# A change to a kernel

A Trainium2 kernel in raw Bass. Each change is traced through the code before it is run; then its result is given, and at the end why.

## The inputs

From the reference program:

~~~python
D_MODEL = 1024
BATCH = 1
SEQ = 256
DEPTH = 1
GRID_W = 64
CTX_LEN = 256
N_MIXERS = 2
CONV_WIDTH = 3
GLA_HEADS = 4
GLA_DK_TOT = D_MODEL // 2
GLA_DV_TOT = D_MODEL
GLA_DK = GLA_DK_TOT // GLA_HEADS
GLA_DV = GLA_DV_TOT // GLA_HEADS
GLA_GATE_RANK = 16
GLA_TAU = 16.0
GLA_CHUNK = 64
D_FF = -(-8 * D_MODEL // (3 * 256)) * 256
N_ADA = 6
EPS = 1e-6
DEPTH_2 = 2
D_FF_2 = 2816
N_NORMS = 6
HEAD_DIM = 64
CONV_CH = 512
CONV_K = 31
SWA_HQ = 8
SWA_HKV = 2
SWA_G = SWA_HQ // SWA_HKV
WINDOW = 128
BLK = 128
FOX_H = 16
AB_IN = 2 * CONV_CH + SWA_HQ * HEAD_DIM + 2 * SWA_HKV * HEAD_DIM
AB_OUT = CONV_CH + SWA_HQ * HEAD_DIM
FOX_IN = 3 * FOX_H * HEAD_DIM + FOX_H
FOX_OUT = FOX_H * HEAD_DIM
NEG = -1e30
_drawn_inputs = setup_inputs
def setup_inputs(seed=0):
    out = dict(first_inputs(seed))
    for name, value in second_inputs(seed + 1).items():
        if name != "x":
            out[name + "_2"] = value
    return out
def setup_inputs(seed=0):
    import zlib
    import numpy as np
    out = dict(_drawn_inputs(seed))
    spreads = {}
    factors = {'norm1_g': 3.016, 'norm2_g': 6.493, 'conv_ln_b_2': 2.976}
    for name, (base, spread) in spreads.items():
        noise = np.random.default_rng([zlib.crc32(name.encode()), seed]).standard_normal(out[name].shape)
        drawn = base * np.exp(spread * noise) if base else spread * noise
        out[name] = __import__('jax').numpy.asarray(drawn.astype(out[name].dtype))
    for name, factor in factors.items():
        out[name] = (out[name] * factor).astype(out[name].dtype)
    return out
~~~

## The kernel

This version passes the check below. Parts that the changes do not touch are left out, as marked.

~~~python
from contextlib import ExitStack
import concourse.bass as bass
from concourse import mybir
ALU = mybir.AluOpType
ACT = mybir.ActivationFunctionType
F32 = mybir.dt.float32
F32R = mybir.dt.float32r
AX_X = mybir.AxisListType.X
P = 128
SEQ = 256
TOKT = SEQ // P
D = 1024
KT = D // P
EPS = 1e-6
NEG = -1e30
SLOT = 2048
NSLOT = 3
FF = 2816
FCH = 256
NCH = FF // FCH
FFN_UNITS = 3 * NCH
# ... lines 22 to 31 left out
FOX_H = 16
GRID_W = 64
AB_IN = 1792
CONV, FFN0, FFN1, AB, FFN2, FFN3, FOX, FFN4 = range(8)
UNITS = {CONV: 16, AB: 11, FOX: 16}
BASE = {}
_n = ADA_FIRST
for _s in range(8):
# ... lines 40 to 55 stand in the diff
    ada_w = w["ada_w"].rearrange("l (kt p) n -> p (l kt) n", p=P)
# ... lines 57 to 67 left out
        layer, half = {FFN1: (0, 0), FFN2: (0, 1), FFN3: (1, 0), FFN4: (1, 1)}[s]
# ... lines 69 to 73 left out
    PRE_ROW = {FFN1: (0, 0), AB: (0, 2), FFN2: (0, 4), FFN3: (1, 0), FOX: (1, 2), FFN4: (1, 4)}
    POST_ROW = {FFN1: (0, 1), AB: (0, 3), FFN2: (0, 5), FFN3: (1, 1), FOX: (1, 3), FFN4: (1, 5)}
    with ExitStack() as ctx:
        def sb(name, shape, dt=F32):
            return ctx.enter_context(nc.sbuf_tensor(name, shape, dt))
        def sem(name):
            return ctx.enter_context(nc.semaphore(name))
        ps = ctx.enter_context(nc.psum_tensor("ps", [P, 8, 512], F32))
        raw = sb("raw", [P, NSLOT, SLOT])
        w_hi = sb("w_hi", [P, NSLOT, SLOT], F32R)
        w_lo = sb("w_lo", [P, NSLOT, SLOT], F32R)
        x = sb("x_sb", [P, TOKT, D])
        tmp = sb("tmp", [P, TOKT, D])
        xn = sb("xn", [P, TOKT, D])
        xT_hi = sb("xT_hi", [P, KT, SEQ], F32R)
        xT_lo = sb("xT_lo", [P, KT, SEQ], F32R)
        yT_hi = sb("yT_hi", [P, KT, SEQ], F32R)
        yT_lo = sb("yT_lo", [P, KT, SEQ], F32R)
        sil = sb("sil", [P, TOKT, FCH])
        hid = sb("hid", [P, TOKT, FCH])
        hT_hi = sb("hT_hi", [P, 2, SEQ], F32R)
        hT_lo = sb("hT_lo", [P, 2, SEQ], F32R)
        rows = sb("rows", [P, 4, D])
        ident = sb("ident", [P, P])
        ones = sb("ones", [P, P])
        upper = sb("upper", [P, P])
        par_rows = sb("par_rows", [P, 2, P])
        par = sb("par", [P, N_PAR])
        cw31 = sb("cw31", [P, N_CW31])
        cond = sb("cond", [P, KT])
        eps = sb("eps", [P, 1])
        warm = sb("warm", [P, 24])
        stat = sb("stat", [P, 3, 32])
# ... lines 107 to 110 left out
        zf_hi = sb("zf_hi", [P, KT, FOX_H], F32R)
        zf_lo = sb("zf_lo", [P, KT, FOX_H], F32R)
# ... lines 113 to 152 left out
        hi_ready = sem("hi_ready")
        raw_done = sem("raw_done")
        w_used = sem("w_used")
        x_landed = sem("x_landed")
        par_landed = sem("par_landed")
# ... lines 158 to 171 left out
        ada_row_v = sem("ada_row_v")
# ... lines 173 to 181 stand in the diff
        xn_done = sem("xn_done")
        xT_ps = sem("xT_ps")
        xT_hi_ok = sem("xT_hi_ok")
        xT_ok = sem("xT_ok")
        rows_landed = sem("rows_landed")
        out_landed = sem("out_landed")
        up_tok0 = sem("up_tok0")
        sil_done = sem("sil_done")
        hid_done = sem("hid_done")
        hT_ps = sem("hT_ps")
        hT_hi_ok = sem("hT_hi_ok")
        hT_ok = sem("hT_ok")
# ... lines 194 to 220 left out
        zf_ok = sem("zf_ok")
        zf_v = sem("zf_v")
        zf_a = sem("zf_a")
        zf_p = sem("zf_p")
# ... lines 225 to 230 left out
        def slot_of(n):
            return n % NSLOT
        def weight_count(n):
            return n - ADA_FIRST + 1
        def y_unit(b):
            return BASE[b] + UNITS.get(b, FFN_UNITS) - 1
# ... lines 237 to 240 left out
        def _(sp):
# ... lines 242 to 251 left out
            def pair_rows(n, wd, k):
                dst = raw[:, slot_of(n), :].rearrange("p (k c) -> p k c", k=2)
                return [(dst[:, i:i + 1, :], wd[:, bass.ds(k + i, 1), :]) for i in range(2)]
            def up_unit(n, gate, up, k0, c0):
# ... lines 256 to 266 stand in the diff
                n = BASE[s]
                load(n, 0, up_unit(n, gate, up, 0, 0))
# ... lines 269 to 275 left out
            sp.dma_start(par_rows[C_COND:C_COND + 8, 0, :], w["c"].rearrange("b (r q) -> (b r) q", q=P)).then_inc(par_landed, 16)
            sp.dma_start(par_rows[C_CONVW:C_CONVW + 24, 0, :], w["conv_w"].rearrange("l k (r q) -> (l k r) q", q=P)).then_inc(par_landed, 16)
# ... lines 278 to 283 stand in the diff
            for n in range(ADA_FIRST):
                load(n, 0, [(raw[:, slot_of(n), h * D:(h + 1) * D], ada_w[:, n, h * D:(h + 1) * D]) for h in range(2)])
                if n == 0:
                    sp.dma_start(x[:, :, :], x_d).then_inc(x_landed, 16)
# ... lines 288 to 332 left out
                    n += 1
# ... lines 334 to 342 stand in the diff
                pe.matmul(o, a_hi, b_lo, start=first, stop=False, skip_group_check=True)
                pe.matmul(o, a_hi, b_hi, start=False, stop=False, skip_group_check=True)
                return pe.matmul(o, a_lo, b_hi, start=False, stop=last, skip_group_check=True)
            def unit(n, j=0):
                pe.wait_ge(raw_done, n + 1 + NSLOT * j)
# ... lines 348 to 360 stand in the diff
                    c = slice(k * 512, (k + 1) * 512)
                    mm = product(ps[:, t, :], xT_hi[:, k0 + k, tok(t)], xT_lo[:, k0 + k, tok(t)], hi[:, c], lo[:, c],
                                 k0 + k == 0, k0 + k == KT - 1)
                return mm
            def turn_hid(s, j):
                for f in range(2):
# ... lines 367 to 375 stand in the diff
                                     hi[:, c], lo[:, c], first and k == 0, last and k == 1)
# ... lines 377 to 388 stand in the diff
                    up_part(n_a, 0, 1, j).then_inc(w_used, 1)
                    turn_hid(s, j_hid)
                    up_part(n_a + 1, 4, 0, j).then_inc(up_tok0, 1)
                    up_part(n_a + 1, 4, 1, j).then_inc(w_used, 1)
                    pe.wait_ge(hT_ok, NCH * f + j_hid + 1)
# ... lines 394 to 407 stand in the diff
                    for k in range(4):
                        for c in range(4):
                            w_k = [v[:, k * 512 + c * P:k * 512 + (c + 1) * P] for v in (hi, lo)]
                            mm = product(ps[:, bank + c // 2, (c % 2) * SEQ:(c % 2 + 1) * SEQ], *w_k,
# ... lines 412 to 417 stand in the diff
                    for t in range(TOKT):
                        for k in range(4):
                            c = slice(k * 512, (k + 1) * 512)
                            mm = product(ps[:, bank + t, :], xT_hi[:, 4 * u + k, tok(t)], xT_lo[:, 4 * u + k, tok(t)],
# ... lines 422 to 427 left out
            def attention(items, first_item, q, k_of, v_of):
# ... lines 429 to 438 left out
                for i in range(items):
# ... lines 440 to 450 left out
                    for g in range(2):
# ... lines 452 to 455 left out
                        pe.matmul(ps[r, o_bank, P:SEQ], v_of(i, g, 0), pT[:, P:2 * P], start=True, stop=False)
# ... lines 457 to 469 stand in the diff
            for m in range(6):
# ... lines 471 to 496 left out
            def mixer_out(s, n, order, waits):
                for i, k0 in enumerate(order):
                    pe.wait_ge(*waits[i])
                    first, last = i == 0, i == len(order) - 1
                    mm = down_part(n + i, yT_hi, yT_lo, k0, 0, first, last)
                    if last:
# ... lines 503 to 518 stand in the diff
                for k in range(KT):
                    product(ps[:, 6, 0:SEQ], hi[:, k * 256:k * 256 + P], lo[:, k * 256:k * 256 + P], xT_hi[:, k, :], xT_lo[:, k, :],
# ... lines 521 to 537 left out
                for t in range(TOKT):
                    pe.wait_ge(ln_out, t + 1)
                    for c in range(CCT):
                        tr = pe.transpose(ps[:, 2 + c // 2, (c % 2) * SEQ + t * P:(c % 2) * SEQ + (t + 1) * P],
                                          ln_y[:, t, tok(c)], ident[:, :])
# ... lines 543 to 562 stand in the diff
                def pairs(first):
                    for i in (first, first + 1):
                        if i >= 2:
                            pe.wait_ge(d_raw, i - 1)
                        for g in range(2):
                            h = 2 * i + g
# ... lines 569 to 575 stand in the diff
                pe.matmul(ps[:, 6, 80:96], ones[:, :], logf[:, 0:16], start=False, stop=True).then_inc(zf_p, 1)
                channel_chunk(n + 2, 2)
# ... lines 578 to 595 left out
                attention(8, 4, q_fox, lambda i: k_fox[:, i, :],
# ... lines 597 to 603 stand in the diff
            warmed = [0]
# ... lines 605 to 608 left out
            def split(n, j=0, wait_used=True):
                v = weight_count(n) - 1
                if n >= TOTAL or n >= limit:
                    return
# ... lines 613 to 669 stand in the diff
            act.activation(par[:, :], ps[:, 6, 0:N_PAR], ACT.Copy).then_inc(par_ready, 1)
            act.activation(cw31[:, :], ps[:, 7, 0:N_CW31], ACT.Copy).then_inc(par_ready, 1)
# ... lines 672 to 684 stand in the diff
                    k = 2 * (r % 4) + i
                    a = act.activation(ada_raw[:, r % ADA_REST_SLOTS, i, :], ada_raw[:, r % ADA_REST_SLOTS, i, :], ACT.Copy,
                                       scale=cond[:, k:k + 1])
# ... lines 688 to 712 left out
            def attention(items, first_item, p, pT, kt0, sink, between):
# ... lines 714 to 726 left out
                for i in range(items):
# ... lines 728 to 731 left out
                    act.activation(pT[:, i % 2, 0, :], ps[:, 4, 0:384], ACT.Copy).then_inc(pT_okA, 1)
                    act.wait_ge(o_ps, item + 1)
# ... lines 734 to 751 stand in the diff
                        act.wait_ge(w_used, weight_count(n + 3))
                        act.activation(sig.rearrange("p a b -> p (a b)"), ps[:, 2:4, :].rearrange("p b n -> p (b n)"),
                                       ACT.Sigmoid).then_inc(evac_a, 1)
# ... lines 755 to 779 left out
                act.activation(yT_hi[:, 0:4, :], ab_y, ACT.Copy).then_inc(yT_hi_ok, 1)
# ... lines 781 to 796 stand in the diff
                act.activation(zf[:, 2, :], zf[:, 1, :], ACT.Exp, scale=-1.0).then_inc(zf_e, 1)
                act.wait_ge(zf_e, 1)
                act.activation(zf[:, 3, :], zf[:, 2, :], ACT.Ln, bias=1.0).then_inc(zf_e, 1)
# ... lines 800 to 832 left out
                attention(8, 4, p_fox, pT_fox, 0, False, lambda i: None)
# ... lines 834 to 844 stand in the diff
            chained = [0]
# ... lines 846 to 849 left out
            def split(n, j=0):
# ... lines 851 to 913 stand in the diff
                dve.wait_ge(landed[slot_of(k)], 32 * (k // NSLOT + 1))
                if k:
                    dve.wait_ge(raw_done, k)
# ... lines 917 to 923 left out
            dve.scalar_tensor_tensor(rows[:, 0, :], ps[:, 2:4, :].rearrange("p b n -> p (b n)"), 1.0, rows[:, 0, :],
# ... lines 925 to 931 stand in the diff
                if k % 2 == 0 and 0 <= m < 6 and m % 3:
                    h = m // 3
                    dve.wait_ge(w_used, weight_count(n + 2 * m + 1))
# ... lines 935 to 965 left out
            dve.scalar_tensor_tensor(rows[:, 0, :], ps[:, 0:2, :].rearrange("p b n -> p (b n)"), 1.0, rows[:, 0, :],
# ... lines 967 to 973 stand in the diff
                    c = 4 * item
# ... lines 975 to 1016 left out
                for i in range(items):
# ... lines 1018 to 1024 left out
                    dve.wait_ge(pT_psd, first_item + i + 1)
                    dve.tensor_copy(pT[:, i % 2, 1, :], ps[:, 5, 0:384]).then_inc(pT_okV, 1)
# ... lines 1027 to 1044 stand in the diff
                    for tp in range(done[0], min(done[0] + count, CONV_K)):
                        for c in range(CCT):
# ... lines 1047 to 1078 left out
                for t in range(TOKT):
                    dve.wait_ge(ln_std, t + 1)
                    link(dve.reciprocal(zf[:, 7, 8 * t + 3:8 * t + 4], zf[:, 7, 8 * t + 2:8 * t + 3]))
                    dve.tensor_scalar(ln_y[:, t, :], ps[:, t, :], zf[:, 7, 8 * t:8 * t + 1], zf[:, 7, 8 * t + 3:8 * t + 4],
                                      ALU.subtract, ALU.mult).then_inc(ln_out, 1)
                dve.wait_ge(yT_hi_ok, 3)
                dve.tensor_tensor(yT_lo[:, 0:4, :], ab_y, yT_hi[:, 0:4, :].bitcast(F32), ALU.subtract).then_inc(yT_ok, 1)
# ... lines 1086 to 1104 stand in the diff
                for t in range(TOKT):
                    o = dve.tensor_tensor(zf[:, 0, t * 16:(t + 1) * 16], ps[:, 6, t * 16:(t + 1) * 16], b_f[:, :], ALU.add)
# ... lines 1107 to 1116 left out
                attention(8, 4, p_fox, fox_bias, None, lambda j: None)
# ... lines 1118 to 1128 stand in the diff
            def link(ins):
# ... lines 1130 to 1150 left out
            for i, section in enumerate(ADA_SECTIONS):
# ... lines 1152 to 1167 left out
                if i == 1:
                    pool.wait_ge(xn_done, 2)
# ... lines 1170 to 1176 stand in the diff
                pool.iota(dist_i[:, 0:P], pattern=[[-1, P]], base=0, channel_multiplier=1)
# ... lines 1178 to 1215 left out
~~~

## The check

Each version is built for the chip and then run in the instruction-level simulator with its race detector on. The run must end, and the outputs must be finite and agree with the reference within bounds. A version can fail by a data race, a semaphore race, a deadlock, NaN or inf, wrong values, a read of memory that it has not written, or a refusal by the build. The simulator fills memory that was never written with NaN and refuses most reads of bytes that still belong to an earlier tile.

## Change 1, to the kernel above

~~~diff
--- before.py
+++ after.py
@@ -40,16 +40,28 @@
     BASE[_s] = _n
     _n += UNITS.get(_s, FFN_UNITS)
 TOTAL = _n
-C_COND, C_CONVW, C_CB, C_LNG, C_LNB = 0, 8, 32, 36, 40
-N_PAR = 44
+C_COND, C_CONVW, C_CB, C_LNG, C_LNB, C_PRE = 0, 8, 32, 36, 40, 44
+N_PAR = C_PRE + 4 * 8
 N_CW31 = CONV_K * CCT
-def post_event(b):
-    return 2 * b
-def pre_event(s):
-    return (0, 1, 3)[s] if s < 3 else 2 * s - 1
+NORMED = (CONV, FFN0, AB, FOX)
+FOLDED = (FFN1, FFN2, FFN3, FFN4)
+def x_count(b, t, h):
+    return 4 * b + 2 * t + h + 1
+def xn_count(s, t):
+    return 2 * NORMED.index(s) + t + 1
+def x_event(s):
+    return s if s < 2 else s + 1
 FINAL_EVENT = 2
-def x_count(b, t):
-    return (1, 5)[b] + t if b < 2 else 2 * (b + 1) + t + 1
+STAT_Y = 18
+def rows_count(b):
+    return 16 * sum(1 + (i + 1 in NORMED) for i in range(FFN0, b + 1))
+def gain_column(n):
+    for i, s in enumerate(FOLDED):
+        o = n - BASE[s]
+        if 0 <= o < FFN_UNITS - 1 and (o < 2 or o % 3 != 1):
+            second = o == 1 or (o > 1 and o % 3 == 0)
+            return C_PRE + 8 * i + (4 if second else 0)
+    return None
 def block_program(nc, out, last_sub=FFN4, **w):
     x_d = w["x"].rearrange("b (t p) d -> p (b t) d", p=P)
     out_d = out.rearrange("b (t p) d -> p (b t) d", p=P)
@@ -173,9 +185,13 @@
         ada0_cleared = sem("ada0_cleared")
         g2_row_landed = sem("g2_row_landed")
         y_tok0 = sem("y_tok0")
-        sq_done = sem("sq_done")
-        std_done = sem("std_done")
-        rstd_done = sem("rstd_done")
+        y_sq = sem("y_sq")
+        y_std = sem("y_std")
+        y_rstd = sem("y_rstd")
+        x_sq = sem("x_sq")
+        x_std = sem("x_std")
+        x_rstd = sem("x_rstd")
+        x_mid = sem("x_mid")
         t_done = sem("t_done")
         x_new = sem("x_new")
         xn_part = sem("xn_part")
@@ -256,11 +272,13 @@
                 dst = raw[:, slot_of(n), :].rearrange("p (k h c) -> p k h c", k=4, h=2)
                 return [(dst[:, :, i, :], wd[:, k0:k0 + 4, bass.ds(c0, FCH)]) for i, wd in enumerate((gate, up))]
             def load_rows(s):
-                sp.wait_ge(xn_done, 2 * s + 2)
+                if s in NORMED:
+                    sp.wait_ge(xn_done, xn_count(s, 1))
+                sp.wait_ge(x_new, x_count(s - 1, 1, 1))
                 post = w["final_g"].rearrange("(a d) -> a d", a=1).to_broadcast([P, D]) if s == FFN0 \
                     else norm_row(*POST_ROW[s])
                 sp.dma_start(rows[:, 1, :], post).then_inc(rows_landed, 16)
-                if s < FFN4:
+                if s + 1 in NORMED:
                     sp.dma_start(rows[:, 0, :], norm_row(*PRE_ROW[s + 1])).then_inc(rows_landed, 16)
             def load_ffn(s):
                 gate, up, down = ffn_weights(s)
@@ -278,6 +296,10 @@
             sp.dma_start(par_rows[C_CB:C_CB + 4, 0, :], w["conv_b_2"].rearrange("l (r q) -> (l r) q", q=P)).then_inc(par_landed, 16)
             sp.dma_start(par_rows[C_LNG:C_LNG + 4, 0, :], w["conv_ln_g_2"].rearrange("l (r q) -> (l r) q", q=P)).then_inc(par_landed, 16)
             sp.dma_start(par_rows[C_LNB:C_LNB + 4, 0, :], w["conv_ln_b_2"].rearrange("l (r q) -> (l r) q", q=P)).then_inc(par_landed, 16)
+            for i, s in enumerate(FOLDED):
+                layer, row = PRE_ROW[s]
+                sp.dma_start(par_rows[C_PRE + 8 * i:C_PRE + 8 * i + 8, 0, :],
+                             w["norm_g_2"][layer, row, :].rearrange("(r q) -> r q", q=P)).then_inc(par_landed, 16)
             sp.dma_start(par_rows[0:N_CW31, 1, :], w["conv_w_2"].rearrange("l k (r q) -> (l k r) q", q=P)).then_inc(par_landed, 16)
             sp.wait_ge(ada0_cleared, 1)
             sp.dma_start(ada_sum0[0:1, :], w["ada_b"][:, 0:2 * D]).then_inc(bias_landed, 16)
@@ -334,9 +356,11 @@
             if last_sub >= FFN4:
                 load_ffn(FFN4)
             for t in range(TOKT):
-                sp.wait_ge(x_new, x_count(last_sub, t))
-                sp.dma_start(out_d[:, t, :], x[:, t, :]).then_inc(out_landed, 16)
-            sp.wait_ge(out_landed, 16 * TOKT)
+                for h in range(2):
+                    sp.wait_ge(x_new, x_count(last_sub, t, h))
+                    c = slice(h * 512, (h + 1) * 512)
+                    sp.dma_start(out_d[:, t, c], x[:, t, c]).then_inc(out_landed, 16)
+            sp.wait_ge(out_landed, 16 * 2 * TOKT)
         @block.tensor
         def _(pe):
             def product(o, a_hi, a_lo, b_hi, b_lo, first, last):
@@ -348,13 +372,15 @@
                 return w_hi[:, slot_of(n), :], w_lo[:, slot_of(n), :]
             def tok(t):
                 return slice(t * P, (t + 1) * P)
-            def turn_x(s):
-                for t in range(TOKT):
-                    pe.wait_ge(xn_done, 2 * s + t + 1)
-                    for h in range(2):
-                        for k in range(4):
-                            tr = pe.transpose(ps[:, 2 * t + h, tok(k)], xn[:, t, tok(4 * h + k)], ident[:, :])
-                        tr.then_inc(xT_ps, 1)
+            def turn_x(s, t):
+                if s in NORMED:
+                    pe.wait_ge(xn_done, xn_count(s, t))
+                for h in range(2):
+                    if s in FOLDED:
+                        pe.wait_ge(x_new, x_count(s - 1, t, h))
+                    for k in range(4):
+                        tr = pe.transpose(ps[:, 2 * t + h, tok(k)], (xn if s in NORMED else x)[:, t, tok(4 * h + k)], ident[:, :])
+                    tr.then_inc(xT_ps, 1)
             def up_part(n, k0, t, j=0):
                 hi, lo = unit(n, j)
                 for k in range(4):
@@ -367,9 +393,9 @@
                     for t in range(TOKT):
                         tr = pe.transpose(ps[:, 2, f * SEQ + t * P:f * SEQ + (t + 1) * P], hid[:, t, tok(f)], ident[:, :])
                 tr.then_inc(hT_ps, 1)
-            def down_part(n, aT_hi, aT_lo, k0, t, first, last, j=0):
+            def down_part(n, aT_hi, aT_lo, k0, t, first, last, j=0, ks=(0, 1)):
                 hi, lo = unit(n, j)
-                for k in range(2):
+                for k in ks:
                     for h in range(2):
                         c = slice(k * D + h * 512, k * D + (h + 1) * 512)
                         mm = product(ps[:, 4 + 2 * t + h, :], aT_hi[:, k0 + k, tok(t)], aT_lo[:, k0 + k, tok(t)],
@@ -377,12 +403,16 @@
                 return mm
             def ffn(s):
                 f, n = ffn_index(s), BASE[s]
-                for t in range(TOKT):
-                    pe.wait_ge(xT_ok, 4 * s + 2 * t + 2)
-                    mm = up_part(n, 0, t)
-                    if t == 1:
-                        mm.then_inc(w_used, 1)
-                    up_part(n + 1, 4, t).then_inc(w_used if t else up_tok0, 1)
+                turn_x(s, 0)
+                pe.wait_ge(xT_ok, 4 * s + 1)
+                up_part(n, 0, 0)
+                turn_x(s, 1)
+                pe.wait_ge(xT_ok, 4 * s + 2)
+                up_part(n + 1, 4, 0).then_inc(up_tok0, 1)
+                pe.wait_ge(xT_ok, 4 * s + 3)
+                up_part(n, 0, 1).then_inc(w_used, 1)
+                pe.wait_ge(xT_ok, 4 * s + 4)
+                up_part(n + 1, 4, 1).then_inc(w_used, 1)
                 def chunk(n_a, j_hid, j, first):
                     pe.wait_ge(hid_done, 2 * (NCH * f + j_hid + 1))
                     up_part(n_a, 0, 0, j)
@@ -394,14 +424,24 @@
                     down_part(n_a + 2, hT_hi, hT_lo, 0, 0, first, False, j)
                     down_part(n_a + 2, hT_hi, hT_lo, 0, 1, first, False, j).then_inc(w_used, 1)
                 chunk(n + 2, 0, 0, True)
-                with pe.Fori(1, NCH - 1) as i:
+                with pe.Fori(1, NCH - 2) as i:
                     chunk(n + 2, i, i, False)
+                last = n + FFN_UNITS - 1
+                pe.wait_ge(hid_done, 2 * (NCH * f + NCH - 1))
+                up_part(last - 3, 0, 0)
+                up_part(last - 3, 0, 1).then_inc(w_used, 1)
+                turn_hid(s, NCH - 2)
+                up_part(last - 2, 4, 0).then_inc(up_tok0, 1)
+                up_part(last - 2, 4, 1).then_inc(w_used, 1)
+                pe.wait_ge(hT_ok, NCH * (f + 1) - 1)
+                down_part(last - 1, hT_hi, hT_lo, 0, 0, False, False, ks=(0,))
                 pe.wait_ge(hid_done, 2 * NCH * (f + 1))
                 turn_hid(s, NCH - 1)
+                down_part(last - 1, hT_hi, hT_lo, 0, 0, False, False, ks=(1,))
+                down_part(last - 1, hT_hi, hT_lo, 0, 1, False, False).then_inc(w_used, 1)
                 pe.wait_ge(hT_ok, NCH * (f + 1))
-                last = n + FFN_UNITS - 1
-                down_part(last, hT_hi, hT_lo, 0, 0, False, True).then_inc(y_tok0, 1)
-                down_part(last, hT_hi, hT_lo, 0, 1, False, True).then_inc(w_used, 1)
+                down_part(last, yT_hi, yT_lo, 0, 0, False, True).then_inc(y_tok0, 1)
+                down_part(last, yT_hi, yT_lo, 0, 1, False, True).then_inc(w_used, 1)
             def channel_chunk(n, bank):
                 for u in range(2):
                     hi, lo = unit(n + u)
@@ -412,6 +452,24 @@
                                          xT_hi[:, 4 * u + k, :], xT_lo[:, 4 * u + k, :],
                                          u == 0 and k == 0 and c % 2 == 0, u == 1 and k == 3)
                     mm.then_inc(w_used, 1)
+            def first_chunk(s, between):
+                n = BASE[s]
+                for t in range(TOKT):
+                    for u in range(2):
+                        if u == 0:
+                            pe.wait_ge(xT_ok, 4 * s + 2 * t + 2)
+                        hi, lo = unit(n + u)
+                        for k in range(4):
+                            for c in range(4):
+                                w_k = [v[:, k * 512 + c * P:k * 512 + (c + 1) * P] for v in (hi, lo)]
+                                mm = product(ps[:, c // 2, (c % 2) * SEQ + t * P:(c % 2) * SEQ + (t + 1) * P], *w_k,
+                                             xT_hi[:, 4 * u + k, tok(t)], xT_lo[:, 4 * u + k, tok(t)],
+                                             t == 0 and u == 0 and k == 0 and c % 2 == 0, u == 1 and k == 3)
+                        if t == 0 and u == 0:
+                            turn_x(s, 1)
+                        if t == 1:
+                            mm.then_inc(w_used, 1)
+                    between(t)
             def token_chunk(n, bank):
                 for u in range(2):
                     hi, lo = unit(n + u)
@@ -457,13 +515,14 @@
                         mm = pe.matmul(ps[r, o_bank, P:SEQ], v_of(i, g, 1), pT[:, 2 * P:3 * P], start=False, stop=True)
                     mm.then_inc(o_ps, 1)
             pe.wait_ge(consts, 1)
-            pe.wait_ge(par_landed, 96)
+            pe.wait_ge(par_landed, 160)
             pe.transpose(ps[:, 6, 0:N_PAR], par_rows[0:N_PAR, 0, :], ident[0:N_PAR, 0:N_PAR])
             pe.transpose(ps[:, 7, 0:N_CW31], par_rows[0:N_CW31, 1, :], ident[0:N_CW31, 0:N_CW31]).then_inc(par_ps, 1)
             pe.wait_ge(raw_done, ADA_FIRST)
             row_everywhere(0, ada_sum0[:, 0:D])
             row_everywhere(2, ada_sum0[:, D:2 * D])
-            turn_x(CONV)
+            for t in range(TOKT):
+                turn_x(CONV, t)
             pe.wait_ge(xT_ok, 4)
             n = BASE[CONV]
             pe.wait_ge(par_ready, 3)
@@ -503,16 +562,13 @@
                         mm.then_inc(y_tok0, 1)
                     down_part(n + i, yT_hi, yT_lo, k0, 1, first, last).then_inc(w_used, 1)
             if last_sub >= FFN0:
-                turn_x(FFN0)
                 ffn(FFN0)
             if last_sub >= FFN1:
-                turn_x(FFN1)
                 ffn(FFN1)
             if last_sub >= AB:
-                turn_x(AB)
-                pe.wait_ge(xT_ok, 4 * AB + 4)
+                turn_x(AB, 0)
                 n = BASE[AB]
-                channel_chunk(n, 0)
+                first_chunk(AB, lambda t: None)
                 channel_chunk(n + 2, 2)
                 channel_chunk(n + 4, 4)
                 hi, lo = unit(n + 6)
@@ -543,20 +599,21 @@
                     tr.then_inc(lnT_ps, 1)
                 mixer_out(AB, n + 7, (4, 6, 0, 2), [(oT_ok, 4), (oT_ok, 4), (yT_ok, 3), (yT_ok, 3)])
             if last_sub >= FFN2:
-                turn_x(FFN2)
                 ffn(FFN2)
             if last_sub >= FFN3:
-                turn_x(FFN3)
                 ffn(FFN3)
             if last_sub >= FOX:
-                turn_x(FOX)
-                pe.wait_ge(xT_ok, 4 * FOX + 4)
-                pe.wait_ge(zf_ok, 2)
-                for t in range(TOKT):
-                    for k in range(KT):
-                        mm = product(ps[:, 6, t * FOX_H:(t + 1) * FOX_H], xT_hi[:, k, tok(t)], xT_lo[:, k, tok(t)],
-                                     zf_hi[:, k, :], zf_lo[:, k, :], k == 0, k == KT - 1)
-                mm.then_inc(zf_p, 1)
+                turn_x(FOX, 0)
+                def forget(t):
+                    if t:
+                        return
+                    pe.wait_ge(xT_ok, 4 * FOX + 4)
+                    pe.wait_ge(zf_ok, 2)
+                    for tt in range(TOKT):
+                        for k in range(KT):
+                            mm = product(ps[:, 6, tt * FOX_H:(tt + 1) * FOX_H], xT_hi[:, k, tok(tt)], xT_lo[:, k, tok(tt)],
+                                         zf_hi[:, k, :], zf_lo[:, k, :], k == 0, k == KT - 1)
+                    mm.then_inc(zf_p, 1)
                 n = BASE[FOX]
                 logf = zf[:, 5, :]
                 c_tok = zf[:, 6, :]
@@ -569,7 +626,7 @@
                             mm = pe.matmul(ps[:, 6 + i % 2, g * SEQ:(g + 1) * SEQ],
                                            ident[0:FOX_H, h:h + 1].to_broadcast([FOX_H, P]), cT[:, :], start=True, stop=True)
                         mm.then_inc(d_ps, 1)
-                channel_chunk(n, 0)
+                first_chunk(FOX, forget)
                 pe.wait_ge(zf_v, 1)
                 pe.matmul(ps[:, 6, 64:80], upper[:, :], logf[:, 0:16], start=True, stop=True)
                 pe.matmul(ps[:, 6, 80:96], upper[:, :], logf[:, 16:32], start=True, stop=False)
@@ -597,7 +654,6 @@
                           lambda i, g, b: v_fox[:, b, (2 * i + g) * DH:(2 * i + g + 1) * DH])
                 mixer_out(FOX, n + 12, (0, 2, 4, 6), [(oT_ok, 12)] * 4)
             if last_sub >= FFN4:
-                turn_x(FFN4)
                 ffn(FFN4)
         @block.scalar
         def _(act):
@@ -613,57 +669,93 @@
                 act.wait_ge(landed[slot_of(n)], 32 * (n // NSLOT + 1 + j) if isinstance(j, int) else j * 32 + 32 * (n // NSLOT + 1))
                 if not (isinstance(j, int) and v + NSLOT * j < NSLOT):
                     act.wait_ge(w_used, v - NSLOT + 1 + NSLOT * j)
-                act.activation(w_hi[:, slot_of(n), :], raw[:, slot_of(n), :], ACT.Copy).then_inc(hi_ready, 1)
+                g = gain_column(n)
+                if g is None:
+                    act.activation(w_hi[:, slot_of(n), :], raw[:, slot_of(n), :], ACT.Copy).then_inc(hi_ready, 1)
+                else:
+                    for k in range(4):
+                        c = slice(k * 512, (k + 1) * 512)
+                        a = act.activation(w_hi[:, slot_of(n), c], raw[:, slot_of(n), c], ACT.Copy, scale=par[:, g + k:g + k + 1])
+                    a.then_inc(hi_ready, 1)
             limit = y_unit(last_sub) + 1
-            def root(e, t):
-                act.wait_ge(sq_done, 2 * e + t + 1)
-                c = 2 * e + t
-                act.activation(stat[:, 1, c:c + 1], stat[:, 0, c:c + 1], ACT.Sqrt, bias=eps[:, 0:1]).then_inc(std_done, 1)
-            def square(e, t, src):
-                c = 2 * e + t
-                act.activation(xn[:, t, :], src, ACT.Square, scale=D ** -0.5, accum_out=stat[:, 0, c:c + 1]).then_inc(sq_done, 1)
-            def close(b):
+            def square_root(c, src, junk, sq, std, count):
+                act.activation(junk, src, ACT.Square, scale=D ** -0.5, accum_out=stat[:, 0, c:c + 1]).then_inc(sq, 1)
+                act.wait_ge(sq, count)
+                act.activation(stat[:, 1, c:c + 1], stat[:, 0, c:c + 1], ACT.Sqrt, bias=eps[:, 0:1]).then_inc(std, 1)
+            def root_y(b, t):
+                act.wait_ge(w_used if t else y_tok0, weight_count(y_unit(b)) if t else b + 1)
+                e = 2 * (b - FFN1) + t
+                square_root(STAT_Y + e, ps[:, 4 + 2 * t:6 + 2 * t, :].rearrange("p b n -> p (b n)"), xn[:, t, :],
+                            y_sq, y_std, e + 1)
+            def root_x(e, t):
+                square_root(2 * e + t, x[:, t, :], (tmp if e else xn)[:, t, :], x_sq, x_std, 2 * e + t + 1)
+            def turned_hi(s, t):
+                for h in range(2):
+                    act.wait_ge(xT_ps, 4 * s + 2 * t + h + 1)
+                    act.activation(xT_hi[:, 4 * h:4 * h + 4, t * P:(t + 1) * P],
+                                   ps[:, 2 * t + h, :].rearrange("p (k c) -> p k c", k=4), ACT.Copy).then_inc(xT_hi_ok, 1)
+            def between(b, func=None):
+                s = b + 1
                 warm_up(ACT.Sqrt)
-                for t in range(TOKT):
-                    if b > FFN0:
-                        act.wait_ge(w_used if t else y_tok0, weight_count(y_unit(b)) if t else b + 1)
-                        square(post_event(b), t, ps[:, 4 + 2 * t:6 + 2 * t, :].rearrange("p b n -> p (b n)"))
-                        root(post_event(b), t)
-            def mean_square_x(e, t, count):
-                act.wait_ge(x_new, count)
-                square(e, t, x[:, t, :])
-                root(e, t)
-            def open_sub(s, func):
-                if s > CONV:
-                    for t in range(TOKT):
-                        mean_square_x(pre_event(s), t, x_count(s - 1, t))
-                for t in range(TOKT):
-                    for h in range(2):
-                        act.wait_ge(xT_ps, 4 * s + 2 * t + h + 1)
-                        act.activation(xT_hi[:, 4 * h:4 * h + 4, t * P:(t + 1) * P],
-                                       ps[:, 2 * t + h, :].rearrange("p (k c) -> p k c", k=4), ACT.Copy).then_inc(xT_hi_ok, 1)
+                def before(t):
+                    act.wait_ge(x_new, x_count(b, t, 1))
+                    root_x(x_event(s), t)
+                def after(t):
+                    if b == FFN0:
+                        act.wait_ge(x_mid, t + 1)
+                        root_x(FINAL_EVENT, t)
+                    elif b > FFN0:
+                        root_y(b, t)
+                if s in FOLDED:
+                    after(0)
+                    turned_hi(s, 0)
+                    after(1)
+                    before(0)
+                    turned_hi(s, 1)
+                    before(1)
+                elif s in NORMED:
+                    after(0)
+                    before(0)
+                    after(1)
+                    turned_hi(s, 0)
+                    before(1)
+                    turned_hi(s, 1)
+                else:
+                    after(0)
+                    after(1)
                 if func is not None:
                     warm_up(func)
             def ffn(s):
                 f, n = ffn_index(s), BASE[s]
                 v = weight_count(n)
-                def chunk(j, last=False):
-                    if not last or n + 3 * j + 2 < limit:
-                        split(n + 2, j) if not isinstance(j, int) else split(n + 2 + 3 * j)
+                def gates(j):
                     for t in range(TOKT):
                         if t == 0:
                             act.wait_ge(up_tok0, NCH * f + 1 + j)
                         else:
                             act.wait_ge(w_used, v + 1 if isinstance(j, int) and j == 0 else v + 3 * j)
-                        act.activation(sil[:, t, :], ps[:, t, 0:FCH], ACT.Silu).then_inc(sil_done, 1)
-                    for c in (3, 4):
-                        split(n + c, j) if not isinstance(j, int) else split(n + c + 3 * j)
+                        c = 2 * x_event(s) + t
+                        act.activation(sil[:, t, :], ps[:, t, 0:FCH], ACT.Silu,
+                                       scale=stat[:, 2, c:c + 1] if s in FOLDED else 1.0).then_inc(sil_done, 1)
+                def turned(j, dst):
                     act.wait_ge(hT_ps, NCH * f + 1 + j)
-                    act.activation(hT_hi[:, :, :], ps[:, 2, :].rearrange("p (f c) -> p f c", f=2), ACT.Copy).then_inc(hT_hi_ok, 1)
+                    act.activation(dst, ps[:, 2, :].rearrange("p (f c) -> p f c", f=2), ACT.Copy).then_inc(hT_hi_ok, 1)
+                def chunk(j):
+                    split(n + 2, j)
+                    gates(j)
+                    split(n + 3, j)
+                    split(n + 4, j)
+                    turned(j, hT_hi[:, :, :])
+                if s in FOLDED:
+                    act.wait_ge(x_rstd, 2 * x_event(s) + 2)
                 chunk(0)
                 with act.Fori(1, NCH - 1) as j:
                     chunk(j)
-                chunk(NCH - 1, True)
+                split(n + FFN_UNITS - 1)
+                gates(NCH - 1)
+                turned(NCH - 1, yT_hi[:, 0:2, :])
+                split(n + FFN_UNITS)
+                split(n + FFN_UNITS + 1)
             act.wait_ge(par_ps, 1)
             act.wait_ge(consts, 1)
             act.activation(cond[:, :], ps[:, 6, C_COND:C_COND + KT], ACT.Silu).then_inc(par_ready, 1)
@@ -672,13 +764,13 @@
             act.wait_ge(par_ready, 3)
             act.wait_ge(x_landed, 16)
             for t in range(TOKT):
-                square(0, t, x[:, t, :])
-                root(0, t)
+                root_x(0, t)
             split(BASE[CONV])
             split(BASE[CONV] + 1)
             act.wait_ge(ada_ps, 1)
             act.activation(rows[:, 3, :], ps[:, 0:2, :].rearrange("p b n -> p (b n)"), ACT.Copy).then_inc(ada_row_a, 1)
-            open_sub(CONV, None)
+            for t in range(TOKT):
+                turned_hi(CONV, t)
             def ada_scale(r):
                 act.wait_ge(ada_landed[r % ADA_REST_SLOTS], 16 * (r // ADA_REST_SLOTS + 1))
                 for i in range(2):
@@ -734,18 +826,13 @@
                     act.activation(yT_hi[:, kt0 + i, :], ps[:, 6 + i % 2, 0:SEQ], ACT.Copy).then_inc(oT_hi_ok, 1)
                     between(i)
             if last_sub >= FFN0:
-                close(CONV)
-                open_sub(FFN0, ACT.Silu)
+                between(CONV, ACT.Silu)
                 ffn(FFN0)
             if last_sub >= FFN1:
-                close(FFN0)
-                for t in range(TOKT):
-                    mean_square_x(FINAL_EVENT, t, 3 + t)
-                open_sub(FFN1, ACT.Silu)
+                between(FFN0, ACT.Silu)
                 ffn(FFN1)
             if last_sub >= AB:
-                close(FFN1)
-                open_sub(AB, ACT.Sigmoid)
+                between(FFN1, ACT.Sigmoid)
                 n = BASE[AB]
                 for k in range(2, 10):
                     if k == 7:
@@ -781,16 +868,13 @@
                 for k in range(10, 13):
                     split(n + k)
             if last_sub >= FFN2:
-                close(AB)
-                open_sub(FFN2, ACT.Silu)
+                between(AB, ACT.Silu)
                 ffn(FFN2)
             if last_sub >= FFN3:
-                close(FFN2)
-                open_sub(FFN3, ACT.Silu)
+                between(FFN2, ACT.Silu)
                 ffn(FFN3)
             if last_sub >= FOX:
-                close(FFN3)
-                open_sub(FOX, ACT.Exp)
+                between(FFN3, ACT.Exp)
                 n = BASE[FOX]
                 split(n + 2)
                 act.wait_ge(zf_z, 1)
@@ -834,11 +918,10 @@
                 for k in range(15, 18):
                     split(n + k)
             if last_sub >= FFN4:
-                close(FOX)
-                open_sub(FFN4, ACT.Silu)
+                between(FOX, ACT.Silu)
                 ffn(FFN4)
             if last_sub > FFN0:
-                close(last_sub)
+                between(last_sub)
         @block.vector
         def _(dve):
             limit = y_unit(last_sub) + 1
@@ -851,63 +934,112 @@
                 if n >= limit:
                     return
                 dve.wait_ge(hi_ready, weight_count(n) + NSLOT * j)
-                dve.tensor_tensor(w_lo[:, slot_of(n), :], raw[:, slot_of(n), :], w_hi[:, slot_of(n), :].bitcast(F32),
-                                  ALU.subtract).then_inc(raw_done, 1)
-            def reciprocal_root(e, t):
-                c = 2 * e + t
-                dve.wait_ge(std_done, c + 1)
-                dve.reciprocal(stat[:, 2, c:c + 1], stat[:, 1, c:c + 1]).then_inc(rstd_done, 1)
-                dve.wait_ge(rstd_done, c + 1)
+                g = gain_column(n)
+                if g is None:
+                    dve.tensor_tensor(w_lo[:, slot_of(n), :], raw[:, slot_of(n), :], w_hi[:, slot_of(n), :].bitcast(F32),
+                                      ALU.subtract).then_inc(raw_done, 1)
+                else:
+                    for k in range(4):
+                        c = slice(k * 512, (k + 1) * 512)
+                        o = dve.scalar_tensor_tensor(w_lo[:, slot_of(n), c], raw[:, slot_of(n), c], par[:, g + k:g + k + 1],
+                                                     w_hi[:, slot_of(n), c].bitcast(F32), ALU.mult, ALU.subtract)
+                    o.then_inc(raw_done, 1)
+            def reciprocal_root(c, std, rstd, count):
+                dve.wait_ge(std, count)
+                dve.reciprocal(stat[:, 2, c:c + 1], stat[:, 1, c:c + 1]).then_inc(rstd, 1)
+                dve.wait_ge(rstd, count)
                 return stat[:, 2, c:c + 1]
+            def rms_x(e, t):
+                return reciprocal_root(2 * e + t, x_std, x_rstd, 2 * e + t + 1)
             def output(t):
                 return ps[:, 4 + 2 * t:6 + 2 * t, :].rearrange("p b n -> p (b n)")
-            def close(b):
+            def residual(b, t):
+                if b <= FFN0:
+                    dve.wait_ge(w_used if t else y_tok0, weight_count(y_unit(b)) if t else b + 1)
+                    dve.tensor_tensor(tmp[:, t, :], output(t), rows[:, 2 if b else 1, :], ALU.mult).then_inc(t_done, 1)
+                    scale = 1.0
+                else:
+                    e = 2 * (b - FFN1) + t
+                    r = reciprocal_root(STAT_Y + e, y_std, y_rstd, e + 1)
+                    dve.scalar_tensor_tensor(tmp[:, t, :], output(t), r, rows[:, 1, :], ALU.mult, ALU.mult).then_inc(t_done, 1)
+                    scale = 1.0 if b in (AB, FOX) else 0.5
+                dve.wait_ge(t_done, 2 * b + t + 1)
+                for h in range(2):
+                    c = slice(h * 512, (h + 1) * 512)
+                    o = dve.scalar_tensor_tensor(x[:, t, c], tmp[:, t, c], scale, x[:, t, c], ALU.mult, ALU.add)
+                    if b != FFN0:
+                        o.then_inc(x_new, 1)
+                if b == FFN0:
+                    o.then_inc(x_mid, 1)
+                    r = rms_x(FINAL_EVENT, t)
+                    for h in range(2):
+                        c = slice(h * 512, (h + 1) * 512)
+                        dve.scalar_tensor_tensor(x[:, t, c], x[:, t, c], r, rows[:, 1, c], ALU.mult, ALU.mult).then_inc(x_new, 1)
+            def norm_x(s, t):
+                r = rms_x(x_event(s), t)
+                o = dve.scalar_tensor_tensor(xn[:, t, :], x[:, t, :], r, rows[:, 0, :], ALU.mult, ALU.mult)
+                if s <= FFN0:
+                    o.then_inc(xn_part, 1)
+                    dve.wait_ge(xn_part, 2 * s + t + 1)
+                    o = dve.tensor_tensor(xn[:, t, :], xn[:, t, :], rows[:, 3, :], ALU.add)
+                o.then_inc(xn_done, 1)
+            def turned_lo(s, t):
+                for h in range(2):
+                    at = xT_lo[:, 4 * h:4 * h + 4, t * P:(t + 1) * P]
+                    dve.wait_ge(xT_hi_ok, 4 * s + 2 * t + h + 1)
+                    dve.tensor_tensor(at, ps[:, 2 * t + h, :].rearrange("p (k c) -> p k c", k=4),
+                                      xT_hi[:, 4 * h:4 * h + 4, t * P:(t + 1) * P].bitcast(F32), ALU.subtract).then_inc(xT_ok, 1)
+            def between(b):
+                s = b + 1
                 if b > CONV:
-                    dve.wait_ge(rows_landed, 16 * 2 * b if b < FFN4 else 16 * (2 * b - 1))
-                for t in range(TOKT):
-                    if b <= FFN0:
-                        dve.wait_ge(w_used if t else y_tok0, weight_count(y_unit(b)) if t else b + 1)
-                        dve.tensor_tensor(tmp[:, t, :], output(t), rows[:, 2 if b else 1, :], ALU.mult).then_inc(t_done, 1)
-                        scale = 1.0
-                    else:
-                        r = reciprocal_root(post_event(b), t)
-                        dve.scalar_tensor_tensor(tmp[:, t, :], output(t), r, rows[:, 1, :], ALU.mult, ALU.mult).then_inc(t_done, 1)
-                        scale = 1.0 if b in (AB, FOX) else 0.5
-                    dve.wait_ge(t_done, 2 * b + t + 1)
-                    dve.scalar_tensor_tensor(x[:, t, :], tmp[:, t, :], scale, x[:, t, :], ALU.mult, ALU.add).then_inc(x_new, 1)
-            def open_sub(s):
-                for t in range(TOKT):
-                    r = reciprocal_root(pre_event(s), t)
-                    n = dve.scalar_tensor_tensor(xn[:, t, :], x[:, t, :], r, rows[:, 0, :], ALU.mult, ALU.mult)
-                    if s <= FFN0:
-                        n.then_inc(xn_part, 1)
-                        dve.wait_ge(xn_part, 2 * s + t + 1)
-                        n = dve.tensor_tensor(xn[:, t, :], xn[:, t, :], rows[:, 3, :], ALU.add)
-                    n.then_inc(xn_done, 1)
-                for t in range(TOKT):
-                    for h in range(2):
-                        at = xT_lo[:, 4 * h:4 * h + 4, t * P:(t + 1) * P]
-                        dve.wait_ge(xT_hi_ok, 4 * s + 2 * t + h + 1)
-                        dve.tensor_tensor(at, ps[:, 2 * t + h, :].rearrange("p (k c) -> p k c", k=4),
-                                          xT_hi[:, 4 * h:4 * h + 4, t * P:(t + 1) * P].bitcast(F32), ALU.subtract).then_inc(xT_ok, 1)
+                    dve.wait_ge(rows_landed, rows_count(b))
+                if s in FOLDED:
+                    residual(b, 0)
+                    turned_lo(s, 0)
+                    residual(b, 1)
+                    rms_x(x_event(s), 0)
+                    turned_lo(s, 1)
+                    rms_x(x_event(s), 1)
+                elif s in NORMED:
+                    residual(b, 0)
+                    norm_x(s, 0)
+                    residual(b, 1)
+                    turned_lo(s, 0)
+                    norm_x(s, 1)
+                    turned_lo(s, 1)
+                else:
+                    residual(b, 0)
+                    residual(b, 1)
             def ffn(s):
                 f, n = ffn_index(s), BASE[s]
-                def chunk(j):
-                    fixed = isinstance(j, int)
-                    at = (lambda c: split(n + c + 3 * j)) if fixed else (lambda c: split(n + c, j))
-                    at(2) if not fixed or n + 2 + 3 * j < limit else None
+                def hidden(j):
                     for t in range(TOKT):
                         dve.wait_ge(sil_done, 2 * NCH * f + t + 1 + 2 * j)
-                        dve.tensor_tensor(hid[:, t, :], ps[:, t, FCH:2 * FCH], sil[:, t, :], ALU.mult).then_inc(hid_done, 1)
-                    at(3)
-                    at(4)
+                        up = ps[:, t, FCH:2 * FCH]
+                        if s in FOLDED:
+                            c = 2 * x_event(s) + t
+                            o = dve.scalar_tensor_tensor(hid[:, t, :], up, stat[:, 2, c:c + 1], sil[:, t, :], ALU.mult, ALU.mult)
+                        else:
+                            o = dve.tensor_tensor(hid[:, t, :], up, sil[:, t, :], ALU.mult)
+                        o.then_inc(hid_done, 1)
+                def turned(j, dst, hi):
                     dve.wait_ge(hT_hi_ok, NCH * f + 1 + j)
-                    dve.tensor_tensor(hT_lo[:, :, :], ps[:, 2, :].rearrange("p (f c) -> p f c", f=2),
-                                      hT_hi[:, :, :].bitcast(F32), ALU.subtract).then_inc(hT_ok, 1)
+                    dve.tensor_tensor(dst, ps[:, 2, :].rearrange("p (f c) -> p f c", f=2), hi.bitcast(F32),
+                                      ALU.subtract).then_inc(hT_ok, 1)
+                def chunk(j):
+                    split(n + 2, j)
+                    hidden(j)
+                    split(n + 3, j)
+                    split(n + 4, j)
+                    turned(j, hT_lo[:, :, :], hT_hi[:, :, :])
                 chunk(0)
                 with dve.Fori(1, NCH - 1) as j:
                     chunk(j)
-                chunk(NCH - 1)
+                split(n + FFN_UNITS - 1)
+                hidden(NCH - 1)
+                turned(NCH - 1, yT_lo[:, 0:2, :], yT_hi[:, 0:2, :])
+                split(n + FFN_UNITS)
+                split(n + FFN_UNITS + 1)
             dve.wait_ge(par_ready, 1)
             dve.wait_ge(bias_landed, 16)
             for k in range(KT):
@@ -925,7 +1057,10 @@
                                      ALU.add, ALU.mult).then_inc(ada_row_v, 1)
             dve.wait_ge(ada_row_v, 1)
             dve.wait_ge(ada_row_a, 1)
-            open_sub(CONV)
+            for t in range(TOKT):
+                norm_x(CONV, t)
+            for t in range(TOKT):
+                turned_lo(CONV, t)
             dve.wait_ge(pads, 1)
             for k in range(2, 18):
                 m = (k - 4) // 2
@@ -967,7 +1102,7 @@
                                      ALU.add, ALU.mult).then_inc(ada_row_v, 1)
             dve.wait_ge(ada_row_v, 2)
             dve.wait_ge(ada_row_a, 4)
-            close(CONV)
+            between(CONV)
             def attention(items, first_item, p, bias_of, sink, idle):
                 def scaled(i):
                     item = first_item + i
@@ -1027,18 +1162,12 @@
                     idle(3 * i + 2)
                 out_lo(items - 1)
             if last_sub >= FFN0:
-                open_sub(FFN0)
                 ffn(FFN0)
             if last_sub >= FFN1:
-                close(FFN0)
-                for t in range(TOKT):
-                    r = reciprocal_root(FINAL_EVENT, t)
-                    dve.scalar_tensor_tensor(x[:, t, :], x[:, t, :], r, rows[:, 1, :], ALU.mult, ALU.mult).then_inc(x_new, 1)
-                open_sub(FFN1)
+                between(FFN0)
                 ffn(FFN1)
             if last_sub >= AB:
-                close(FFN1)
-                open_sub(AB)
+                between(FFN1)
                 n = BASE[AB]
                 done = [0]
                 def taps(count):
@@ -1086,19 +1215,16 @@
                 for k in range(10, 13):
                     split(n + k)
             if last_sub >= FFN2:
-                close(AB)
-                open_sub(FFN2)
+                between(AB)
                 ffn(FFN2)
             if last_sub >= FFN3:
-                close(FFN2)
-                open_sub(FFN3)
+                between(FFN2)
                 dve.tensor_copy(zf_hi[:, :, :], zf_raw[:, :, :]).then_inc(zf_ok, 1)
                 dve.wait_ge(zf_ok, 1)
                 dve.tensor_tensor(zf_lo[:, :, :], zf_raw[:, :, :], zf_hi[:, :, :].bitcast(F32), ALU.subtract).then_inc(zf_ok, 1)
                 ffn(FFN3)
             if last_sub >= FOX:
-                close(FFN3)
-                open_sub(FOX)
+                between(FFN3)
                 n = BASE[FOX]
                 split(n + 2)
                 dve.wait_ge(zf_p, 1)
@@ -1118,11 +1244,10 @@
                 for k in range(15, 18):
                     split(n + k)
             if last_sub >= FFN4:
-                close(FOX)
-                open_sub(FFN4)
+                between(FOX)
                 ffn(FFN4)
             if last_sub > CONV:
-                close(last_sub)
+                between(last_sub)
         @block.gpsimd
         def _(pool):
             step = [0]
@@ -1170,7 +1295,7 @@
                     pool.dma_start(rows[:, 0, :], w["norm2_g"].to_broadcast([P, D])).then_inc(g2_row_landed, 16)
             if last_sub >= AB:
                 pool.wait_ge(ada_ps, 6)
-                pool.wait_ge(x_new, 1)
+                pool.wait_ge(x_new, x_count(CONV, 0, 0))
                 pool.memset(a_pad[:, :, 0:CONV_K - 1], 0.0).then_inc(pads, 1)
                 dist_i = pT_ab[:, 0, 0, :].bitcast(mybir.dt.int32)
                 dist = pT_ab[:, 0, 1, :]
~~~

### Trace

1. Hunks in order.
- Constants: `N_PAR` 44 to 76; new counts `x_count`, `xn_count`, `x_event`, `rows_count`, `gain_column`.
- Semaphores: `sq/std/rstd_done` become `y_*` and `x_*`; `x_mid` is added.
- SP: `load_rows` waits; four gain DMAs; half-row stores.
- PE: `turn_x` per token, reading `x` for FOLDED; `down_part` gets `ks`; `ffn` is reordered and its last trip unrolled, ending on `yT`; `first_chunk` on banks 0 and 1; `par_landed` 160; FOX `forget` in bank 6.
- ACT: split scaled by `par`; `between`; silu scaled by `stat`; `root_x` junk in `tmp`.
- DVE: matching split, `residual` in halves, `norm_x`, `hidden`, last `turned` into `yT_lo`.
- Pool: wait `x_count(CONV, 0, 0)`.

2. Parameters. Are all 76 rows written? 0..43 as before, then 44+8i for i=0..3 ends at 76. Ten DMAs give 160, the wait. `ps[:, 6, 0:76]` is within one bank. `par` grows 128 bytes; the full space total cannot be formed from the printed lines.

3. Stat columns. `x_event` gives 0,1,(2 final),3..8, columns 0..17. `STAT_Y` + e, with e = 2*(7-2)+1 = 11, gives 29, inside 32. ACT raises `x_sq` in the order 2e+t+1: for b=FFN0, `after(0)` 5, `after(1)` 6, `before` 7 and 8. DVE's `rms_x` follows that order. No value is skipped.

4. `x_new`. CONV adds 4; FFN0 adds none in the residual (only `x_mid`, once per token) and 4 in the final scaling; each later b adds 4. `x_count(b,t,h)` = 4b+2t+h+1 therefore fits. Pool's wait stays 1, but it now means half a token. Could `a_pad` alias that half of `tmp` or `x`? The view is left out; yet `tmp` is written again by token 1 and by later residuals, before the pads are used in AB, so such an alias would already have destroyed the pads. The value still shows that DVE has reached the CONV residual.

5. Rows. `rows_count`: FFN0 16, FFN1 48, AB 64, FFN2 80, FFN3 112, FOX 128, FFN4 144. `load_rows` issues two DMAs exactly for s=FFN1 and FFN3. Is `rows[:, 1]` overwritten under a reader? `sp.wait_ge(x_new, x_count(s - 1, 1, 1))` follows the last residual, final scaling included. `rows[:, 0]` is last read by `norm_x` of FFN0 or AB, whose `xn_done` SP has awaited at 4 or 6.

6. FOLDED handoff. ACT: after(0), hi(0), after(1), before(0), hi(1), before(1). DVE: residual 0, lo(0), residual 1, rms 0, lo(1), rms 1. PE: turn 0, `xT_ok` 4s+1, up n token 0, turn 1. Is there a cycle? For b > FFN0, `residual(b,1)` needs `root_y(b,1)`, which needs `w_used` from the last down part, issued before turn 0; for b=FFN0 it waits for `w_used` itself, and its final scaling for `root_x(FINAL_EVENT, 1)`, which needs only `x_mid` from the same residual's first part. `turned_lo(s,0)` needs only turn 0. `before(0)` needs `x_new` from residual 0. The chain ends.

7. Banks there. Up n token 0 writes bank 0 after 4s+1, when ACT and DVE have read bank 0; bank 1 may still be read, but nothing writes it until 4s+3. Turn 1 writes 2 and 3, whose last readers preceded DVE's residual. Residual reads 4..7. PSUM conflicts go by bank and quadrant, and these banks are distinct.

8. Junk in `tmp`. Does ACT overwrite it while DVE reads? `before(t)` waits for `x_count(b, t, 1)`, after both halves; FINAL waits `x_mid`, placed on the second half. The next DVE write to `tmp[:, t]` follows `rms_x`, hence `x_std`. `xn` junk of `root_y` precedes `norm_x` of the same token through the y and x chain. Views over these buffers are left out.

9. FFN loop. PE `Fori(1, 9)` covers 1..8; the unrolled trip 9 uses n+29, n+30, n+31 = last-3, last-2, last-1. `hid_done` 2*(11f+10) and `hT_ok` 11f+10 fit j_hid=9. ACT and DVE loop 1..9, then split n+32, gates(10), turned, split n+33 and n+34. Gates(10) wait v+30, reached after last-2. `turn_hid(10)` overwrites bank 2 only after `hT_ok` 11(f+1)-1. `hT` is still read by ks=(1,), but the new values go to `yT`, so it is intact. Split n+34 waits for last-1, which PE finishes without it. Bank 4 keeps accumulating, as its start flag is False.

10. `yT` chunk 0:2 is written by ACT (`yT_hi`) and DVE (`yT_lo`) before `hT_ok` 11(f+1), and PE reads with k0=0. Earlier readers of `yT` finished before the previous sub's residual of token 1.

11. Gain columns. o=0, 2, 5.. use the first four K tiles; o=1, 3, 6.. the second; o=4, 7.. and 32 are down. `up_unit`'s layout puts 512 columns per K tile, matching `c`. Inside `Fori` the class of n+2, n+3, n+4 repeats every three. AB's 11, 12 and FOX's 16, 17 fall to FFN2 and FFN4 offsets 0 and 1. Is the algebra right? r scales gate before silu and up afterwards, equal to norming first. ACT silu waits `x_rstd` 2e+2. `par` is covered by `par_ready` 3 on ACT, and by `hi_ready` for DVE. The increment sits only on the fourth piece; the Trainium skill calls ScalarE and VectorE strict FIFO, and the passing `ada_scale` loop has a similar shape.

12. `first_chunk`. Start at t=0, u=0, k=0, c even clears the bank's bits; the odd c and t=1 columns meet clear bits and overwrite, then add, as the Trainium skill's PSUM page states. Turn 1 goes to banks 2, 3. t=1 awaits 4s+4. `w_used` rises only at t=1, n then n+1, while split n+2 needs only n-1. `forget` writes bank 6 after 4*FOX+4, past `residual(b,1)`.

13. `xn_done` is renumbered: AB 5, 6 and FOX 7, 8. The printed waits use `xn_count`, and Pool's 2 is unchanged. Left-out lines cannot be checked. Output stores total 64, as waited.

14. Weighing. No printed line yields a race, a cycle or a wrong value. The riskiest new access is the last hidden chunk going to `yT` while `hT` is read, closed by `pe.wait_ge(hT_ok, NCH * (f + 1))` before the `yT` down part; next comes `tmp` as ACT's junk, closed by `x_count(b, t, 1)` and `x_std`. Residual doubt lies in hidden aliases. The version is expected to pass.

Verdict before the run: it passes the check (chance of passing: 80 in 100).

### Result

The version passed the check.

## Why change 1 passed

A near version failed with a data race:

~~~text
PsumBankConflict: PSUM bank conflict (core 0): PE WRITE(ps) and the earlier Activation READ(ps) both use PSUM bank 1, partitions 0-31, and nothing orders them: the earlier instruction is Activation instruction #300 and engine PE is only synchronized with Activation instructions through #299.
Prior Instruction I-5199 : ACT Activation wait:S[xT_ps]>=14 out=[dt.float32r@xT_hi_set+1024:[[2048, 128], [256, 4], [1, 128]]] in=[dt.float32@ps_set+512:[[4096, 128], [1, 512]], 0, 1, 0] func=ActivationFunctionType.Copy  update:S[xT_hi_ok]++1
[cut]
~~~

From that version to this one:

~~~diff
--- before.py
+++ after.py
@@ -457,5 +457,6 @@
                 for t in range(TOKT):
                     for u in range(2):
-                        pe.wait_ge(xT_ok, 4 * s + 2 * t + u + 1)
+                        if u == 0:
+                            pe.wait_ge(xT_ok, 4 * s + 2 * t + 2)
                         hi, lo = unit(n + u)
                         for k in range(4):
~~~

The easiest place to break is the first matmul group in `first_chunk`. Its output `ps[:, c // 2, ...]` runs over c = 0..3, so even token 0 with u = 0 writes banks 0 and 1. `turn_x(s, 0)` has just filled those banks with halves h = 0 and h = 1, which ACT and then DVE still have to read.

For AB, 4s = 12. The near version waited for `xT_ok` 4s + 2t + u + 1 = 13, which proves only that bank 0 has been read. Its message names an Activation read of bank 1, `wait:S[xT_ps]>=14`, output at `xT_hi_set+1024`: half h = 1 of token 0. PE was synchronized only through instruction #299, and the read is #300.

This version waits for `4 * s + 2 * t + 2` = 14 before any matmul. DVE raises `xT_ok` to 14 after it has read bank 1, and that read follows ACT's through `xT_hi_ok`.

`ffn` may start at 4s + 1, because `up_part` for token 0 writes bank 0 alone. The deciding rule, stated by the message and by the Trainium skill's PSUM page, is that two engines on one bank and quadrant must be ordered, whichever columns they touch. The simulator pass does not settle the chip run, which is not run.

The trace in hindsight. The forecast was right, but the deciding wait went unexamined. Step 7 tested banks against `xT_ok` for `ffn` only. Step 12 treated `first_chunk` and cited "t=1 awaits 4s+4", yet never the t = 0 wait of 4s + 2 nor that token 0 already writes banks 0 and 1. Step 14 ranked the `yT` chunk as riskiest, while the near run shows a thinner margin here.

Step 11's likeness to the `ada_scale` loop leans on a left-out increment, and step 4's remark on a `tmp` alias is a guess about a left-out view. Steps 8 and 13 left hidden views and waits open. The result settles those doubts for the simulator: no race, unwritten read or wrong value was reported.

To carry over. When matmuls are moved up to start on partly evacuated PSUM, list every bank that the first group writes, and check that its wait covers the last reader of each bank as well as the operand it needs.
